# A change to a kernel

A Trainium2 kernel in Tile. Each change is traced through the code before it is run; then its result is given, and at the end why.

## The inputs

From the reference program:

~~~python
D_MODEL = 1024
BATCH = 1
SEQ = 1024
DEPTH = 2
DEC_BATCH = 8
DEC_SEQ = 8
PAST_LEN = 8192
PAGE_SIZE = 128
N_MIXERS = 2
N_A_LAYERS = (DEPTH + 1) // 2
N_B_LAYERS = DEPTH // 2
D_RNN = D_MODEL
RG_BLOCKS = 16
RG_BW = D_RNN // RG_BLOCKS
CONV_W = 4
RG_C = 8.0
GLA_HEADS = 4
GLA_DK = D_MODEL // 2
GLA_DV = D_MODEL
GLA_HK = GLA_DK // GLA_HEADS
GLA_HV = GLA_DV // GLA_HEADS
GLA_RANK = 16
GLA_TAU = 16.0
GLA_CHUNK = 64
GLA_IN = 2 * GLA_DK + 2 * GLA_DV + GLA_RANK
N_MEM = 256
XA_HEADS = 4
XA_HD = D_MODEL // XA_HEADS
D_FF = 4 * D_MODEL
EPS = 1e-6
kernel_name = "hybrid_rglru_gla_memxattn_step"
~~~

The reference program's inputs, by name, type and shape:

~~~text
x_prompt: float32 [1, 1024, 1024]
x_sample: float32 [8, 8, 1024]
mem_prompt: float32 [1, 256, 1024]
state_rglru_h: float32 [1, 8, 1024]
state_rglru_conv: float32 [1, 8, 3, 1024]
state_gla_S: float32 [1, 8, 4, 128, 256]
cache_mem_k: float32 [2, 8, 256, 4, 256]
cache_mem_v: float32 [2, 8, 256, 4, 256]
norm_mix_g: float32 [2, 1024]
norm_xa_g: float32 [2, 1024]
norm_mem_g: float32 [2, 1024]
norm_mlp_g: float32 [2, 1024]
final_norm_g: float32 [1024]
rg_w_in: float32 [1, 1024, 2048]
rg_conv_w: float32 [1, 4, 1024]
rg_conv_b: float32 [1, 1024]
rg_w_a: float32 [1, 16, 64, 64]
rg_b_a: float32 [1, 1024]
rg_w_x: float32 [1, 16, 64, 64]
rg_b_x: float32 [1, 1024]
rg_lambda: float32 [1, 1024]
rg_w_out: float32 [1, 1024, 1024]
gla_w_in: float32 [1, 1024, 3088]
gla_w_a2: float32 [1, 16, 512]
gla_b_a: float32 [1, 512]
gla_norm_g: float32 [1, 256]
gla_w_out: float32 [1, 1024, 1024]
xa_wq: float32 [2, 1024, 1024]
xa_wk: float32 [2, 1024, 1024]
xa_wv: float32 [2, 1024, 1024]
xa_wo: float32 [2, 1024, 1024]
mlp_w1: float32 [2, 1024, 4096]
mlp_w2: float32 [2, 4096, 1024]
~~~

## The kernel

This version passes the check below. Parts that the changes do not touch are left out, as marked.

~~~python
import types
from contextlib import ExitStack
import concourse.bass as bass
import concourse.tile as tile
from concourse import mybir
from concourse.masks import make_identity
F32 = mybir.dt.float32
R32 = mybir.dt.float32r
U8 = mybir.dt.uint8
AF = mybir.ActivationFunctionType
OP = mybir.AluOpType
AX = mybir.AxisListType
D = 1024
NK = D // 128
EPS = 1e-6
COL = [0, 384, 768]
WID = [384, 384, 320]
PRO = [384, 384, 256]
NC = len(COL)
TILES = [[(0, 0, 128), (1, 128, 128), (2, 256, 128)], [(3, 0, 128), (4, 128, 128), (5, 256, 128)],
         [(6, 0, 128), (7, 128, 128), (8, 256, 64)]]
PTILES = [[t for t in ts if t[2] == 128] for ts in TILES]
MAXW = max(WID)
V_MIX, V_XA, V_MEM, V_MLP, V_FIN = 0, 2, 4, 6, 8
V_CW, V_CB, V_BA, V_BX, V_LAM, V_H0, V_CS, V_GB, V_GN = 9, 13, 14, 15, 16, 17, 25, 49, 50
V_N = 51
UNITS = {"kv": 32, "rg": 24, "xa": 16, "ml": 64, "gl": 32}
def f32(ap):
    return ap.bitcast(F32)
def strided(ap, dims):
    return bass.AP(tensor=ap.tensor, offset=ap.offset, ap=[list(ap.ap[0])] + [list(d) for d in dims])
class Step:
    def __init__(self, tc, a, ctx):
        self.tc, self.nc, self.a, self.ctx = tc, tc.nc, a, ctx
        pool = lambda name, bufs=1, **kw: ctx.enter_context(tc.tile_pool(name=name, bufs=bufs, **kw))
# ... lines 36 to 51 left out
    def ps(self, tag, bufs):
        return self.pp.tile([128, 512], F32, name=tag, tag=tag, bufs=bufs)
    def pa(self):
        return self.ps("pa", 2)
    def pb(self):
        return self.ps("pb", 3)
    def pm(self):
        return self.ps("pm", 3)
    def small(self, tag, cols, bufs=4):
        return self.sp.tile([128, cols], F32, name=tag, tag=tag, bufs=bufs)
    def new_phase(self, name, more_raw=0):
        self.more_raw = more_raw
        self.phase_end += UNITS[name[:2]]
        if self.phase_stack is not None:
            self.phase_stack.close()
        self.phase_stack = ExitStack()
        self.ph = self.phase_stack.enter_context(self.tc.tile_pool(name=name, bufs=1))
    def t(self, tag, shape, dtype=F32, bufs=1):
        return self.ph.tile(shape, dtype, name=tag, tag=tag, bufs=bufs)
    def mm3(self, out, lh, ll, rh, rl, first, last):
        mm = self.nc.tensor.matmul
        mm(out, lh, rh, start=first, stop=False)
        mm(out, lh, rl, start=False, stop=False)
        self.last_mm = mm(out, ll, rh, start=False, stop=last)
    def unit_list(self):
        a, u = self.a, []
        def cols(w, c0):
            for half in range(2):
                u.append(("in", w[half * 512:half * 512 + 512, c0:c0 + 256].rearrange("(k p) m -> p k m", p=128)))
        def pair(w, c0, c1):
            for half in range(2):
                r = slice(half * 512, half * 512 + 512)
                u.append(("two", (w[r, c0:c0 + 128].rearrange("(k p) m -> p k m", p=128),
                                  w[r, c1:c1 + 128].rearrange("(k p) m -> p k m", p=128))))
        def rows(w, r0):
            for i in range(2):
                u.append(("out", w[r0 + i * 128:r0 + i * 128 + 128, :]))
# ... lines 89 to 111 left out
    RING = 4
    def pump(self, loads=None, also=None):
        nc = self.nc
        while True:
# ... lines 116 to 119 left out
            if n < len(self.units) and (own or more) and (loads is None or n < loads):
                self.raw_at[n] = "raw" if own else "more"
                if own:
                    raw = self.wp.tile([128, 1024], F32, name="raw", tag="raw", bufs=1)
# ... lines 124 to 143 left out
            if n < self.n_load and loads is None and (n < self.RING or n - self.RING in self.freed):
                raw = self.raws.pop(n)
                del self.raw_at[n]
                hi = self.wp.tile([128, 1024], R32, name="whi", tag="whi", bufs=self.RING)
                lo = self.wp.tile([128, 1024], R32, name="wlo", tag="wlo", bufs=self.RING)
# ... lines 149 to 158 left out
    def get(self):
        out = []
        self.pump()
        for _ in range(2):
            n = self.n_get
            assert n in self.ready, (n, self.n_split, self.n_load)
            hi, lo = self.ready.pop(n)
            out.append((n, hi, lo))
            self.n_get += 1
        return out
    def free(self, us):
        for n, _, _ in us:
            self.freed.add(n)
        self.pump()
    def between_halves(self):
        self.mid = [(n - 1, fn) for n, fn in self.mid]
        if self.mid and self.mid[0][0] <= 0:
            self.mid.pop(0)[1]()
    def pop(self):
        if self.pend:
            self.pend.pop(0)()
    def need(self, c, norm):
        while self.normed[c] != norm:
            assert self.pend, (c, norm)
            self.pop()
    def need_rstd(self, c, norm):
        while self.rstd_done[c] != norm:
            assert self.mid, (c, norm)
            self.mid.pop(0)[1]()
    def gemm_in(self, us, c, banks=None):
# ... lines 189 to 201 left out
        return p
    def gemm_tok(self, us, c, t0, tw, out):
        for half, (_, hi, lo) in enumerate(us):
            hv, lv = (t.rearrange("p (k m) -> p k m", k=4) for t in (hi, lo))
            for kk in range(4):
                k = half * 4 + kk
                xs = slice(t0, t0 + tw)
                mm = self.nc.tensor.matmul
                mm(out, self.xh[c][:, k, xs], hv[:, kk, :], start=k == 0, stop=False)
                mm(out, self.xh[c][:, k, xs], lv[:, kk, :], start=False, stop=False)
                mm(out, self.xl[c][:, k, xs], hv[:, kk, :], start=False, stop=k == 7)
    def gemm_out(self, us, hT, c, norm=None, last=False):
        nc, w = self.nc, WID[c]
        hh, hl = hT
        per = 512 // w
# ... lines 217 to 236 left out
    def queue_out(self, us, hT, c, norm):
        self.pend.append(lambda: self.gemm_out(us, hT, c, norm, c == NC - 1))
    def hidden(self):
        hh = self.hp.tile([128, 2, MAXW], R32, name="hh", tag="hh", bufs=2)
        hl = self.hp.tile([128, 2, MAXW], R32, name="hl", tag="hl", bufs=2)
        return hh, hl
    def norm_tile(self, c, m, norm):
        nc, w = self.nc, WID[c]
        x = self.x[c][:, m, :]
        if m == 0:
            self.acc[c] = self.sp.tile([128, MAXW], F32, name="acc", tag="acc", bufs=2)
            nc.scalar.activation(self.acc[c][:, :w], x, AF.Square)
        else:
            sq = self.sp.tile([128, MAXW], F32, name="sq", tag="sq", bufs=2)
# ... lines 251 to 260 left out
    def norm_end(self, c, norm):
        self.normed[c] = norm
        if norm != V_FIN:
            self.mid.append((2, lambda: self.rstd_sum(c, norm)))
        elif c == 0:
            self.mid.append((1, lambda: self.tok_sum(0)))
            self.last_pieces()
        elif c == NC - 1:
            self.rstd_sum(c, norm)
    def inv_rms(self, out, ms, rows, cols):
        nc = self.nc
        t = self.small("irms", 4)
        r, cs = out[:rows], slice(0, cols)
        nc.scalar.activation(t[:rows, cs], ms, AF.Ln, bias=self.eps[:rows, :])
        nc.scalar.activation(r, t[:rows, cs], AF.Exp, scale=-0.5)
        u = self.small("irms2", 4)
        nc.vector.scalar_tensor_tensor(u[:rows, cs], ms, EPS, r, op0=OP.add, op1=OP.mult)
        nc.vector.tensor_mul(u[:rows, cs], u[:rows, cs], r)
        nc.vector.tensor_scalar(u[:rows, cs], u[:rows, cs], -0.5, 1.5, op0=OP.mult, op1=OP.add)
        nc.vector.tensor_mul(r, r, u[:rows, cs])
    def rstd_sum(self, c, norm):
# ... lines 282 to 288 left out
        else:
            ah, al = (self.sp.tile([128, MAXW], R32, name=n, tag="sq", bufs=2)[:, :w] for n in ("ah", "al"))
# ... lines 291 to 296 left out
        u = self.sp.tile([128, MAXW], F32, name="nu", tag="acc", bufs=2)[:, :w]
# ... lines 298 to 306 left out
    def rstd_col(self, c, norm):
        nc = self.nc
        p = self.pm()
        for i, (j, t0, tw) in enumerate(TILES[c]):
            nc.tensor.matmul(p[:tw, i:i + 1], self.rstd[c][:, t0:t0 + tw], self.ident[:, 0:1], start=True, stop=True)
        j0, n = TILES[c][0][0], len(PTILES[c])
        nc.vector.tensor_copy(self.rtok[:, j0:j0 + n], p[:, 0:n])
        if c == NC - 1:
            nc.vector.tensor_copy(self.rtok[:64, 8:9], p[:64, n:n + 1])
        self.rstd_done[c] = norm
    def in_order(self, mm):
        if self.last_mm is not None:
            self.tc.add_manual_dep(mm.ins, self.last_mm.ins.name, mybir.DependencyInfo(
                mybir.DependencyClass.NoSync, mybir.DependencyReason.DATA), reason="order")
    def tok_sum(self, c):
        nc = self.nc
        p = self.pm()
        for i, (j, t0, tw) in enumerate(TILES[c]):
            mm = nc.tensor.matmul(p[:tw, i:i + 1], self.acc[c][:, t0:t0 + tw], self.ones, start=True, stop=True)
            if i == 0:
                self.in_order(mm)
        j0, n = TILES[c][0][0], len(PTILES[c])
        self.inv_rms(self.rtok[:, j0:j0 + n], p[:, 0:n], 128, n)
    def tok_row(self, c):
        nc, w = self.nc, WID[c]
        p = self.pm()
        for i, (j, t0, tw) in enumerate(TILES[c]):
            mm = nc.tensor.transpose(p[:, t0:t0 + tw], self.rtok[:tw, j:j + 1].to_broadcast([tw, 128]), self.ident[:tw, :tw])
            if i == 0:
                self.in_order(mm)
        nc.scalar.copy(self.rstd[c], p[:, :w])
    def on_pool(self, c, m):
        return c < 2 and m % (4, 2)[c] == 0
    def piece(self, c, m):
        nc, w = self.nc, WID[c]
        x = self.x[c][:, m, :]
        if self.on_pool(c, m):
            nc.gpsimd.tensor_mul(x, x, self.rstd[c])
        else:
            mul = nc.vector.scalar_tensor_tensor(x, x, self.vec[:, m, V_FIN:V_FIN + 1], self.rstd[c], op0=OP.mult, op1=OP.mult)
            if c == 1:
                self.tc.add_manual_dep(mul.ins, self.last_acc.ins.name, mybir.DependencyInfo(
                    mybir.DependencyClass.NoSync, mybir.DependencyReason.DATA), reason="order")
        if m % 2:
            nc.sync.dma_start(self.a.yT[:, m - 1:m + 1, COL[c]:COL[c] + w], self.x[c][:, m - 1:m + 1, :])
    def last_pieces(self):
        do = lambda m: lambda: self.piece(0, m)
        no = lambda: None
        first = [no, lambda: self.tok_row(0), no, do(0), do(1), do(2), do(4), do(3)]
        then = [do(5), no, do(6), no, lambda: self.tok_sum(1), do(7), lambda: self.tok_row(1), no]
        self.between = {(c, m): fn for c, fns in ((1, first), (2, then)) for m, fn in enumerate(fns)}
    def finish(self, c):
        for m in range(NK):
            self.piece(c, m)
            if m in (2, 3):
                self.piece(1, m + 4)
    def table(self, ins=None):
        load = self.nc.scalar.preload_act_table_set("natural_log_exp_and_others")
        if ins is not None:
            self.tc.add_manual_dep(load.ins, ins.ins.name, mybir.DependencyInfo(
                mybir.DependencyClass.NoSync, mybir.DependencyReason.DATA), reason="table")
    def consts(self):
        nc, a, cp = self.nc, self.a, self.cp
        self.ident = cp.tile([128, 128], F32, name="ident")
        make_identity(nc, self.ident)
        self.ones_r = cp.tile([128, 128], R32, name="ones_r")
# ... lines 373 to 375 left out
        self.eps = cp.tile([128, 1], F32, name="eps")
        nc.vector.memset(self.eps, EPS)
        self.rtok = cp.tile([128, 9], F32, name="rtok")
        self.vec = cp.tile([128, NK, V_N], F32, name="vec")
        nc.sync.dma_start(self.vec, a.vec)
        self.table()
        self.x = [self.xp.tile([128, NK, WID[c]], F32, name=f"x{c}") for c in range(NC)]
        self.xh = [self.xp.tile([128, NK, WID[c]], R32, name=f"xh{c}") for c in range(NC)]
        self.xl = [self.xp.tile([128, NK, WID[c]], R32, name=f"xl{c}") for c in range(NC)]
        self.rstd = [self.xp.tile([128, WID[c]], F32, name=f"rstd{c}") for c in range(NC)]
        self.acc = [None] * NC
    def mem_kv(self):
# ... lines 388 to 395 left out
        def parts(l, k):
            g = self.vec[:, k, V_MEM + l:V_MEM + l + 1]
            h = hi[l][:, k, :256]
            nc.scalar.activation(h, memT[:, k, :], AF.Copy, scale=g)
            nc.vector.scalar_tensor_tensor(lo[l][:, k, :256], memT[:, k, :], g, f32(h), op0=OP.mult, op1=OP.subtract)
        for k in range(NK):
            parts(0, k)
        acc = self.sp.tile([128, MAXW], F32, name="acc", tag="acc", bufs=2)[:, :256]
        nc.scalar.activation(acc, memT[:, 0, :], AF.Square)
        for k in range(1, NK):
            sq = self.sp.tile([128, MAXW], F32, name="sq", tag="sq", bufs=2)[:, :256]
# ... lines 407 to 410 left out
        def mem_rms():
            p = self.pm()
            for mt in range(2):
                nc.tensor.matmul(p[:, mt:mt + 1], acc[:, mt * 128:mt * 128 + 128], self.ones, start=True, stop=True)
            self.inv_rms(rs, p[:, 0:2], 128, 2)
            p = self.pm()
            for mt in range(2):
                nc.tensor.transpose(p[:, mt * 128:mt * 128 + 128], rs[:, mt:mt + 1].to_broadcast([128, 128]), self.ident)
            nc.scalar.copy(rsb, p[:, :256])
        tiles = [(c, m) for c in range(NC) for m in range(NK)]
        def fill(n, cs=NC - 1):
            for _ in range(n):
                if not tiles or tiles[0][0] >= cs:
                    break
                c, m = tiles.pop(0)
                if m == 4 and c + 1 < NC:
                    self.load_x(c + 1)
                self.norm_tile(c, m, V_MIX)
                if m == NK - 1:
                    self.norm_end(c, V_MIX)
        n = 0
        for l in range(2):
            for is_v in range(2):
                for h in range(4):
                    us = self.get()
                    if n == 0:
                        self.load_x(0)
                    ps = self.pb if n % 2 else self.pa
                    p = [ps(), ps()]
                    for half, (_, wh, wl) in enumerate(us):
                        hv, lv = (t.rearrange("p (k m) -> p k m", k=4) for t in (wh, wl))
                        for m in range(2):
                            sl = slice(m * 128, m * 128 + 128)
                            for kk in range(4):
                                first, last = half == 0 and kk == 0, half == 1 and kk == 3
                                xh, xl = hi[l][:, half * 4 + kk, :256], lo[l][:, half * 4 + kk, :256]
                                o = p[m][:, :256]
                                if is_v:
                                    mm = nc.tensor.matmul
                                    mm(o, xh[:, sl], hv[:, kk, :], start=first, stop=False)
                                    mm(o, xh[:, sl], lv[:, kk, :], start=False, stop=False)
                                    mm(o, xl[:, sl], hv[:, kk, :], start=False, stop=last)
                                else:
                                    self.mm3(o, hv[:, kk, sl], lv[:, kk, sl], xh, xl, first, last)
                    self.free(us)
                    if n == 0:
                        mem_rms()
                    s = self.hp.tile([128, 2, MAXW], F32, name="kvo", tag="hl" if n % 2 else "hh", bufs=2)[:, :, :256]
                    for m in range(2):
                        if is_v:
                            nc.scalar.activation(s[:, m, :], p[m][:, :256], AF.Copy, scale=rs[:, m:m + 1])
                        else:
                            nc.vector.tensor_mul(s[:, m, :], p[m][:, :256], rsb)
                    nc.gpsimd.dma_start((a.mem_v if is_v else a.mem_kT)[l, h].rearrange("(t p) c -> p t c", p=128), s)
                    n += 1
                    if l == 0:
# ... lines 467 to 470 left out
    def load_x(self, c):
        nc, a = self.nc, self.a
        for m in range(0, NK, 4):
            nc.sync.dma_start(self.x[c][:, m:m + 4, :], a.xT[:, m:m + 4, COL[c]:COL[c] + WID[c]])
    def rg_consts(self):
        nc = self.nc
        lam = self.vec[:, :, V_LAM]
        t = lambda n: self.cp.tile([128, 8], F32, name=n)
# ... lines 479 to 495 left out
    def rg_gate_w(self, g):
        nc, a = self.nc, self.a
        hi = self.t("gwh", [128, 2, 2, 128], R32)
        lo = self.t("gwl", [128, 2, 2, 128], R32)
        for f in range(2):
            raw = self.sp.tile([128, MAXW], F32, name="gw", tag="sq", bufs=2)
            w = raw[:, :256].rearrange("p (q j) -> p q j", q=2)
            nc.gpsimd.memset(raw[:, :256], 0.0)
            for q, src in enumerate((a.rg_w_a[0], a.rg_w_x[0])):
                for s in range(2):
                    nc.sync.dma_start(w[s * 64:s * 64 + 64, q, s * 64:s * 64 + 64], src[4 * g + 2 * f + s])
            nc.scalar.copy(hi[:, f], w)
            nc.vector.tensor_sub(lo[:, f], w, f32(hi[:, f]))
        return hi, lo
    def rg(self, next_norm):
# ... lines 511 to 515 left out
        def Y(us, us_o, g, c):
# ... lines 517 to 524 left out
            if (g, c) == (3, NC - 1):
                self.table(gelu)
            nc.vector.tensor_mul(z, z, xc.pop(c)[:, :, :w])
            hT = self.hidden()
            nc.scalar.copy(hT[0][:, :, :w], z)
            nc.vector.tensor_sub(hT[1][:, :, :w], z, f32(hT[0][:, :, :w]))
            self.queue_out(us_o, hT, c, next_norm if g == 3 else None)
        def X(us, g, c):
            self.need(c, V_MIX)
# ... lines 534 to 540 left out
            for f in range(2):
                ff = 2 * g + f
                s = self.t("xs", [128, 3 + MAXW], F32, 2)
                if c == 0:
                    nc.vector.memset(s[:, 0:3], 0.0)
                else:
                    nc.gpsimd.tensor_copy(s[:, 0:3], halo[:, f, :])
                nc.vector.tensor_mul(s[:, 3:3 + pw], p[f][:, :pw], self.rstd[c][:, :pw])
                nc.gpsimd.tensor_copy(halo[:, f, :], s[:, pw:pw + 3])
                parts = [(lambda j, s=s: s[:, j:j + pw], xc[c][:, f, :pw])]
                if c == NC - 1:
                    sv = s[:, 259:347].rearrange("p (b t) -> p b t", b=8)
                    nc.gpsimd.tensor_copy(sv[:, :, 0:3], self.vec[:, ff, V_CS:V_CS + 24].rearrange("p (b j) -> p b j", b=8))
                    nc.vector.tensor_mul(sv[:, :, 3:11], p[f][:, 256:320].rearrange("p (b t) -> p b t", b=8),
                                         self.rstd[c][:, 256:320].rearrange("p (b t) -> p b t", b=8))
                    parts.append((lambda j, sv=sv: sv[:, :, j:j + 8], xc[c][:, f, 256:320].rearrange("p (b t) -> p b t", b=8)))
                    nc.gpsimd.tensor_copy(self.stage[:, ff, 0:24].rearrange("p (b j) -> p b j", b=8), sv[:, :, 8:11])
                    nc.gpsimd.tensor_copy(self.stage[:, ff, 24:27], s[:, 256:259])
                todo.append((ff, parts))
            for ff, parts in todo:
                for src, dst in parts:
                    nc.vector.tensor_scalar(dst, src(0), self.vec[:, ff, V_CW:V_CW + 1], self.vec[:, ff, V_CB:V_CB + 1],
                                            op0=OP.mult, op1=OP.add)
                    for j in range(1, 4):
                        nc.vector.scalar_tensor_tensor(dst, src(j), self.vec[:, ff, V_CW + j:V_CW + j + 1], dst,
                                                       op0=OP.mult, op1=OP.add)
            ch = self.t("xch", [128, 2, MAXW], R32, 1)
            cl = self.t("xcl", [128, 2, MAXW], R32, 1)
            nc.scalar.copy(ch[:, :, :w], xc[c][:, :, :w])
            nc.vector.tensor_sub(cl[:, :, :w], xc[c][:, :, :w], f32(ch[:, :, :w]))
            xcs[c] = (ch, cl)
        def G(gw, g, c):
            w = WID[c]
            gh, gl = gw
            ch, cl = xcs.pop(c)
            h = xc[c][:, :, :w]
            r, i, e = (self.t(n, [128, 2, MAXW])[:, :, :w] for n in ("rt", "it", "et"))
            for f in range(2):
                for d, q, v in ((r, 0, V_BA), (i, 1, V_BX)):
                    p = self.pm()
                    self.mm3(p[:, :w], gh[:, f, q, :], gl[:, f, q, :], ch[:, f, :w], cl[:, f, :w], True, True)
                    nc.scalar.activation(d[:, f], p[:, :w], AF.Sigmoid, bias=self.vec[:, 2 * g + f, v:v + 1])
            nc.vector.tensor_mul(i, i, h)
            for f in range(2):
                sc = slice(2 * g + f, 2 * g + f + 1)
                nc.scalar.activation(e[:, f], r[:, f], AF.Exp, scale=self.m8[:, sc])
                nc.scalar.activation(r[:, f], r[:, f], AF.Tanh, scale=self.p8[:, sc])
# ... lines 588 to 599 left out
            for f in range(2):
                ff = 2 * g + f
                nc.vector.tensor_tensor_scan(h[:, f], e[:, f], i[:, f], 0.0 if c == 0 else self.hl_prev[:, ff:ff + 1],
                                             OP.mult, OP.add)
            if c < NC - 1:
                nc.gpsimd.tensor_copy(self.hl_prev[:, 2 * g:2 * g + 2], h[:, :, PRO[c] - 1])
            else:
                st = self.stage[:, 2 * g:2 * g + 2, :]
                nc.gpsimd.tensor_copy(st[:, :, 35], h[:, :, 255])
                nc.gpsimd.tensor_copy(st[:, :, 27:35], h[:, :, 256:320].rearrange("p f (b t) -> p f b t", b=8)[:, :, :, 7])
        for g in range(4):
            self.pop()
            us_x = self.get()
            us_o = []
            X(us_x, g, 0)
            gw = self.rg_gate_w(g)
            self.pop()
            X(us_x, g, 1)
            self.pop()
            G(gw, g, 0)
            us_y = self.get()
# ... lines 621 to 626 left out
            Y(us_y, us_o, g, 2)
        nc.gpsimd.dma_start(a.rg_state, self.stage)
    def mlp(self, l, next_norm):
        nc = self.nc
        norm = V_MLP + l
        self.new_phase(f"mlp{l}", 1)
        self.wide_out = True
        for g in range(16):
            if g == 15:
                self.wide_out = False
            ua = ub = None
            outs = []
            for c in range(NC):
# ... lines 640 to 651 left out
                nc.scalar.activation(r, r, AF.Square)
                nc.scalar.copy(hh[:, :, :w], r)
                nc.vector.tensor_sub(hl[:, :, :w], r, f32(hh[:, :, :w]))
                self.pop()
                if c == 0:
                    ub = self.get()
                self.queue_out(ub, (hh, hl), c, next_norm if g == 15 else None)
    def xattn(self, l, next_norm):
        nc, a = self.nc, self.a
        norm = V_XA + l
        self.new_phase(f"xa{l}")
        qs = self.t("qs", [128, 2, 8, 32])
        nc.gpsimd.memset(qs, 0.0)
        st = {}
        def split(ch, cl, src):
            nc.scalar.copy(ch, src)
            nc.vector.tensor_sub(cl, src, f32(ch))
        def load(src, tag="kvt", bufs=8):
            t = self.t(tag, [128, 2, 256], F32, bufs)
            nc.sync.dma_start(t, src.rearrange("(t p) c -> p t c", p=128))
            return t
        def load_split(src, tag):
            raw = load(src, "kvr", 1)
            hi = self.t(tag + "h", [128, 2, 256], R32)
            lo = self.t(tag + "l", [128, 2, 256], R32)
            split(hi, lo, raw)
            return hi, lo
        def Q(h, c):
# ... lines 680 to 687 left out
            for f in range(2):
                nc.vector.scalar_tensor_tensor(q[:, f, :], p[f][:, :pw], 1.0 / 16.0, self.rstd[c][:, :pw],
                                               op0=OP.mult, op1=OP.mult)
                if c == NC - 1:
                    v8 = lambda ap: ap.rearrange("p (b t) -> p b t", b=8)
                    nc.vector.scalar_tensor_tensor(qs[:, f, :, 0:8], v8(p[f][:, 256:320]), 1.0 / 16.0,
                                                   v8(self.rstd[c][:, 256:320]), op0=OP.mult, op1=OP.mult)
            qh = self.t("qh", [128, 2, MAXW], R32)[:, :, :pw]
            ql = self.t("ql", [128, 2, MAXW], R32)[:, :, :pw]
            split(qh, ql, q)
            st["q"] = (qh, ql)
        def softmax(p, out):
            mx = self.small("mx", 2)
            sm = self.small("smx", 2)
            n = out.shape[1]
            pv = p[:, :n * 256].rearrange("p (t m) -> p t m", t=n)
            nc.vector.tensor_reduce(mx[:, :n], pv, AX.X, OP.max, negate=True)
            for t in range(n):
                nc.scalar.activation(out[:, t, :], pv[:, t, :], AF.Exp, bias=mx[:, t:t + 1], accum_out=sm[:, t:t + 1])
            nc.vector.reciprocal(sm[:, :n], sm[:, :n])
            for t in range(n):
                nc.vector.tensor_scalar(out[:, t, :], out[:, t, :], sm[:, t:t + 1], None, op0=OP.mult)
        def scores(h, c):
# ... lines 711 to 713 left out
            P = self.t("P", [128, 3, 256])
            for b in range(0, n, 2):
                p = self.pm()
                for t in range(b, min(b + 2, n)):
                    o = p[:, (t - b) * 256:(t - b) * 256 + 256]
                    ts = slice(t * 128, t * 128 + 128)
                    for dt in range(2):
                        mm = nc.tensor.matmul
                        mm(o, qh[:, dt, ts], kh[:, dt, :], start=dt == 0, stop=False)
                        mm(o, qh[:, dt, ts], kl[:, dt, :], start=False, stop=False)
                        mm(o, ql[:, dt, ts], kh[:, dt, :], start=False, stop=dt == 1)
                softmax(p, P[:, b:min(b + 2, n), :])
            st["P", c] = P
        def p_trans(h, c):
            P = st.pop(("P", c))
            pw = PRO[c]
            hh, hl = self.hidden()
            for mt in range(2):
                p = self.pm()
                for t in range(pw // 128):
                    nc.tensor.transpose(p[:, t * 128:t * 128 + 128], P[:, t, mt * 128:mt * 128 + 128], self.ident)
                split(hh[:, mt, :pw], hl[:, mt, :pw], p[:, :pw])
            st["PT"] = (hh, hl)
        def p_v(h, c):
            pw = PRO[c]
            ph_, pl = st.pop("PT")
            vh, vl = st["v"]
            hT = self.hidden()
            for dt in range(2):
                p = self.pm()
                ds = slice(dt * 128, dt * 128 + 128)
                for mt in range(2):
                    self.mm3(p[:, :pw], vh[:, mt, ds], vl[:, mt, ds], ph_[:, mt, :pw], pl[:, mt, :pw], mt == 0, mt == 1)
                split(hT[0][:, dt, :pw], hT[1][:, dt, :pw], p[:, :pw])
            return hT
        def eight(cache, h):
            return [load(cache[l, b, h]) for b in range(8)]
        def dots(out, lhs, rhs):
            for o in range(2):
                for s in range(2):
                    for i in range(4):
                        nc.tensor.matmul(out[i * 32:i * 32 + 32, o * 256:o * 256 + 256], lhs(o, s, i),
                                         rhs[o * 4 + i][:, s, :], start=s == 0, stop=s == 1)
        def turn(src):
            p = self.pm()
            for s in range(2):
                for o in range(2):
                    nc.tensor.transpose(p[:, s * 256 + o * 128:s * 256 + o * 128 + 128], src[:, o, s * 128:s * 128 + 128],
                                        self.ident)
            return p.rearrange("p (s o c) -> p s o c", s=2, o=2)
        def sample_s(h, keys):
            st["s"] = self.pb()
            dots(st["s"], lambda o, s, i: qs[:, s, o * 4 + i, :], keys)
        def sample_p(h):
            P = self.t("P", [128, 3, 256])[:, 0:2, :]
            softmax(st.pop("s"), P)
            return P
        def sample_v(h, P, vals, hT):
            p = turn(P)
            pt = self.t("pt", [128, 2, 2, 128])
            nc.scalar.copy(pt, p)
            so = self.pb()
            dots(so, lambda o, s, i: pt[:, s, o, i * 32:i * 32 + 32], vals)
            ot = self.t("q", [128, 2, MAXW])[:, :, 0:256]
            nc.vector.tensor_copy(ot, so.rearrange("p (a b) -> p a b", a=2))
            p = turn(ot)
            for s in range(2):
                view = lambda t: t[:, s, 256:320].rearrange("p (o i t) -> p o i t", o=2, i=4)
                split(view(hT[0]), view(hT[1]), p[:, s].rearrange("p o (i c) -> p o i c", i=4)[:, :, :, 0:8])
# ... lines 783 to 785 left out
        Q(0, 0)
        self.pop()
        scores(0, 0)
        for n, (h, c) in enumerate(items):
            if c == 0:
                st["v"] = load_split(a.mem_v[l, h], "v")
                uo = None
            nxt = items[n + 1] if n + 1 < len(items) else None
            tail = c == NC - 1
            if c == NC - 2:
                keys = eight(a.cache_kT, h)
            if nxt:
                self.need(nxt[1], norm)
                Q(*nxt)
            p_trans(h, c)
            if tail:
                sample_s(h, keys)
                vals = eight(a.cache_v, h)
                P = sample_p(h)
            else:
                self.pop()
            hT = p_v(h, c)
            if nxt:
                if nxt[1] == 0:
                    st["k"] = load_split(a.mem_kT[l, nxt[0]], "k")
                scores(*nxt)
            if tail:
                sample_v(h, P, vals, hT)
                self.pop()
            if uo is None:
                uo = self.get()
            self.queue_out(uo, hT, c, next_norm if h == 3 else None)
    def gla(self, next_norm):
        nc, a = self.nc, self.a
        norm = V_MIX + 1
        self.new_phase("gla")
        w_in = a.gla_w_in[0]
        one = self.t("one", [128, 128])
        nc.gpsimd.memset(one, 1.0)
        smask8 = self.t("smask8", [128, 64])
        nc.gpsimd.memset(smask8, 1.0)
        nc.gpsimd.memset(smask8.rearrange("p (n t) -> p n t", t=8)[:, :, 0], 0.0)
        tri = self.t("tt", [128, MAXW], F32, 2)[:, :128]
        nc.gpsimd.affine_select(tri, one, pattern=[[1, 128]], compare_op=OP.is_ge, fill=0.0, base=0, channel_multiplier=-1)
        pmask = self.t("pmask", [128, 128], U8)
        nc.gpsimd.tensor_copy(pmask, tri)
        blk = self.t("blk", [64, 8])
        nc.gpsimd.affine_select(blk, one[:64, :8], pattern=[[-8, 8]], compare_op=OP.is_ge, fill=0.0, base=0, channel_multiplier=1)
        nc.gpsimd.affine_select(blk, blk, pattern=[[8, 8]], compare_op=OP.is_ge, fill=0.0, base=7, channel_multiplier=-1)
        tri8 = self.t("ki", [128, MAXW])[:64, :64]
        nc.gpsimd.tensor_mul(tri8.rearrange("p (b t) -> p b t", b=8), tri[:64, :64].rearrange("p (b t) -> p b t", b=8),
                             blk[:, :, None].to_broadcast([64, 8, 8]))
        smk = self.t("smk", [64, 64], U8)
        nc.gpsimd.tensor_copy(smk, tri8)
        atts = [self.t(f"att{i}", [128, 128]) for i in range(3)]
        att8 = self.t("att8", [64, 64])
        for t in atts + [att8]:
            nc.gpsimd.memset(t, 0.0)
        qm = self.t("qm", [128, 8, 32])
        nc.gpsimd.memset(qm, 0.0)
        awr = self.t("tt", [128, MAXW], F32, 2)[:, :128].rearrange("p (k m) -> p k m", k=NK)
        nc.sync.dma_start(awr, w_in[:, 3072:3088].rearrange("(k p) m -> p k m", p=128))
        awp = self.t("gt", [128, 2, MAXW], R32).rearrange("p f t -> p (f t)").rearrange("p (k m) -> p k m", k=NK)
        av = awp.rearrange("p k (r m) -> p k r m", r=3)
        wide = awr[:, :, None, :].to_broadcast([128, NK, 3, 16])
        nc.scalar.copy(av[:, :, :, 0:16], wide)
        nc.vector.tensor_sub(av[:, :, :, 16:32], wide, f32(av[:, :, :, 0:16]))
        vo = [self.t(f"vo{j}", [128, 256]) for j in range(9)]
        aT, Z, S, s0s = {}, {}, {}, {}
        ss = self.t("oss", [128, 9])
        ro = self.t("oro", [128, 9])
        def a_lo(c):
            w = WID[c]
            p = self.pm()
            for k in range(NK):
                nc.tensor.matmul(p[:96, :w], awp[:, k, :], self.xh[c][:, k, :], start=k == 0, stop=False)
                nc.tensor.matmul(p[:96, :w], awp[:, k, :], self.xl[c][:, k, :], start=False, stop=k == NK - 1)
            self.need_rstd(c, norm)
            tag = "sq" if c < 2 else "acc"
            aT[c] = self.sp.tile([128, MAXW], R32, name="aT", tag=tag, bufs=2)[:96, :w]
            t = self.t("tt", [128, MAXW], F32, 2)[:96, :w]
            nc.vector.tensor_mul(t, p[:96, :w], self.rstd[c][:96, :])
            nc.scalar.copy(aT[c], t)
            nc.vector.tensor_sub(aT[c][32:64, :], t[32:64, :], f32(aT[c][32:64, :]))
        def z_chain(h, c):
            w = WID[c]
            if c == 0:
                raw = self.t("wa2r", [96, 128])
                for i in range(6):
                    nc.sync.dma_start(raw[i * 16:i * 16 + 16, :], a.gla_w_a2[0, :, h * 128:h * 128 + 128])
                Z["w"] = wa2 = self.t("wa2", [96, 128], R32)
                nc.scalar.copy(wa2, raw)
                nc.vector.tensor_sub(wa2[64:96, :], raw[64:96, :], f32(wa2[64:96, :]))
            wa2 = Z["w"]
            p = self.pm()
            nc.tensor.matmul(p[:, :w], wa2, aT[c], start=True, stop=True)
            gb = self.vec[:, h, V_GB:V_GB + 1]
            t = self.t("tt", [128, MAXW], F32, 2)[:, :w]
            e = [self.t("qi", [128, MAXW]), self.t("ki", [128, MAXW]), self.t("ke", [128, MAXW])]
            m = e[1][:, :w]
            bc = self.t("tt", [128, MAXW], F32, 2)[:, :w]
            nc.scalar.activation(t, p[:, :w], AF.Abs, bias=gb)
            nc.scalar.activation(t, t, AF.Exp, scale=-1.0)
            nc.scalar.activation(t, t, AF.Ln, bias=1.0)
            nc.vector.tensor_scalar(m, p[:, :w], gb, 0.0, op0=OP.add, op1=OP.min)
            nc.vector.tensor_sub(m, m, t)
            pw = PRO[c]
            for t0 in range(0, pw, 128):
                nc.vector.tensor_tensor_scan(bc[:, t0:t0 + 128], one, m[:, t0:t0 + 128], 0.0, OP.mult, OP.add)
            if c == NC - 1:
                nc.vector.tensor_tensor_scan(bc[:, pw:], smask8, m[:, pw:], 0.0, OP.mult, OP.add)
            eg = self.t("eg", [128, 16], F32, 2)
            d = self.t("tt", [128, MAXW], F32, 2)
            n = pw // 128
            bv = bc[:, :pw].rearrange("p (n t) -> p n t", t=128)
            view = lambda ap: ap[:, :pw].rearrange("p (n t) -> p n t", t=128)
            nc.scalar.activation(eg[:, 0:n], bv[:, :, 63], AF.Exp, scale=1.0 / 16.0)
            nc.scalar.activation(eg[:, 4:4 + n], bv[:, :, 127], AF.Exp, scale=1.0 / 16.0)
            nc.vector.tensor_sub(view(d), bv, bv[:, :, 63:64].to_broadcast([128, n, 128]))
            nc.scalar.activation(e[0][:, :pw], d[:, :pw], AF.Exp, scale=1.0 / 16.0)
            nc.scalar.activation(e[1][:, :pw], d[:, :pw], AF.Exp, scale=-1.0 / 16.0)
            d = self.t("tt", [128, MAXW], F32, 2)
            nc.vector.tensor_sub(view(d), bv[:, :, 127:128].to_broadcast([128, n, 128]), bv)
            if c == NC - 1:
                sv = bc[:, pw:w].rearrange("p (n t) -> p n t", t=8)
                nc.vector.tensor_sub(d[:, pw:w].rearrange("p (n t) -> p n t", t=8), sv[:, :, 7:8].to_broadcast([128, 8, 8]), sv)
                nc.scalar.activation(eg[:, 8:16], sv[:, :, 7], AF.Exp, scale=1.0 / 16.0)
                nc.scalar.activation(e[0][:, pw:w], bc[:, pw:w], AF.Exp, scale=1.0 / 16.0)
                nc.scalar.activation(e[1][:, pw:w], bc[:, pw:w], AF.Exp, scale=-1.0 / 16.0)
            nc.scalar.activation(e[2][:, :w], d[:, :w], AF.Exp, scale=1.0 / 16.0)
            Z[c] = (*e, eg)
        def V(us, h, c):
            def out(j, tw, p):
                self.need_rstd(c, norm)
                nc.scalar.activation(vo[j][:tw, :], p[:tw, :256], AF.Copy, scale=self.rtok[:tw, j:j + 1])
            last = None
            for j, t0, tw in TILES[c]:
                p = self.pa()
                self.gemm_tok(us, c, t0, tw, p[:tw, :256])
                self.between_halves()
                if last:
                    out(*last)
                last = j, tw, p
            out(*last)
            if c == NC - 1:
                self.free(us)
        def QK(us, h, c):
            w = WID[c]
            p = self.gemm_in(us, c, self.pb)
            if c == NC - 1:
                self.free(us)
            qi, ki, ke, _ = Z[c]
            t = self.t("tt", [128, MAXW], F32, 2)[:, :w]
            nc.vector.scalar_tensor_tensor(t, p[0][:, :w], 128.0 ** -0.5, self.rstd[c], op0=OP.mult, op1=OP.mult)
            nc.vector.tensor_mul(qi[:, :w], qi[:, :w], t)
            t = self.t("tt", [128, MAXW], F32, 2)[:, :w]
            nc.vector.tensor_mul(t, p[1][:, :w], self.rstd[c])
            nc.vector.tensor_mul(ki[:, :w], ki[:, :w], t)
            nc.vector.tensor_mul(ke[:, :w], ke[:, :w], t)
        def core_a(h, c):
            qi, ki, ke, _ = Z[c]
            pk, p = self.pm(), self.pm()
            kT = self.t("kT", [128, MAXW]).rearrange("p (i m) -> p i m", i=3)
            for i, (j, t0, tw) in enumerate(TILES[c]):
                nc.tensor.transpose(pk[:tw, i * 128:i * 128 + 128], ke[:, t0:t0 + tw], self.ident)
            for i, (j, t0, tw) in enumerate(TILES[c]):
                nc.tensor.matmul(p[:tw, i * 128:i * 128 + tw], ki[:, t0:t0 + tw], qi[:, t0:t0 + tw], start=True, stop=True)
            for i, (j, t0, tw) in enumerate(TILES[c]):
                nc.scalar.copy(kT[:tw, i, :], pk[:tw, i * 128:i * 128 + 128])
                nc.vector.copy_predicated(att8 if j == 8 else atts[i], smk if j == 8 else pmask, p[:tw, i * 128:i * 128 + tw])
            pw = PRO[c]
            qh = self.t("qih", [128, MAXW], R32)
            ql = self.t("qil", [128, MAXW], R32)
            nc.scalar.copy(qh[:, :pw], qi[:, :pw])
            nc.vector.tensor_sub(ql[:, :pw], qi[:, :pw], f32(qh[:, :pw]))
            if c == NC - 1:
                nc.gpsimd.tensor_copy(strided(qm[:, 0, 0:1], [[128, 2], [40, 4], [1, 8]]),
                                      qi[:, 256:320].rearrange("p (g b t) -> p g b t", g=2, b=4))
            return kT, qh, ql
        def o_done(j, tw, p):
            nc.vector.tensor_copy(vo[j][:tw, :], p[:tw, :256])
            nc.scalar.activation(p[:tw, :256], p[:tw, :256], AF.Square, accum_out=ss[:tw, j:j + 1])
        def load_s0(h, b):
            s0 = self.t("s0", [128, 2, 256], F32, 4)
            nc.sync.dma_start(s0, a.state_gla_S[0, :, h].rearrange("(g b) k v -> b k g v", g=2)[b])
            s0s[b] = s0
        def states(c, kT):
            eg, out = Z[c][3], []
            for i, (j, t0, tw) in enumerate(PTILES[c]):
                if i % 2 == 0:
                    bank = self.pb()
                kv = bank[:, i % 2 * 256:i % 2 * 256 + 256]
                nc.tensor.matmul(kv, kT[:, i, :], vo[j], start=True, stop=True)
                if (c, i) == (0, 0):
                    S["cur"] = self.t("S", [128, 256])
                    nc.vector.tensor_copy(S["cur"], kv)
                    out.append(None)
                    continue
                st = S["cur"]
                sh, sl = self.t("Sh", [128, 256], R32, 2), self.t("Sl", [128, 256], R32, 2)
                nc.scalar.activation(sh, st, AF.Copy, scale=eg[:, i:i + 1])
                nc.vector.scalar_tensor_tensor(sl, st, eg[:, i:i + 1], f32(sh), op0=OP.mult, op1=OP.subtract)
                nc.vector.scalar_tensor_tensor(st, st, eg[:, 4 + i:5 + i], kv, op0=OP.mult, op1=OP.add)
                out.append((sh, sl))
            return out
        def core_b(h, c, kT, qh, ql, sts):
            eg = Z.pop(c)[3]
            mm = nc.tensor.matmul
            for i, (j, t0, tw) in enumerate(PTILES[c]):
                p = self.pm()
                o, ts = p[:, :256], slice(t0, t0 + 128)
                mm(o, atts[i], vo[j], start=True, stop=sts[i] is None)
                if sts[i] is not None:
                    sh, sl = sts[i]
                    mm(o, qh[:, ts], sh, start=False, stop=False)
                    mm(o, ql[:, ts], sh, start=False, stop=False)
                    mm(o, qh[:, ts], sl, start=False, stop=True)
                o_done(j, tw, p)
            if c == NC - 1:
                nc.gpsimd.dma_start(a.S_prompt[0, 0, h], S.pop("cur"))
                po = self.pm()
                mm(po[:64, :256], att8, vo[8][:64, :], start=True, stop=False)
                for b in range(4):
                    for i in range(2):
                        mm(po[i * 32:i * 32 + 32, :256], qm[:, b + 4 * i, :], s0s[b][:, i, :], start=False, stop=b == 3)
                for b in range(4):
                    s0 = s0s.pop(b)
                    km = self.t("km", [64, 2, 128], F32, 2)
                    nc.vector.tensor_mul(km, kT[:64, 2:3, :].to_broadcast([64, 2, 128]),
                                         blk[:, b::4, None].to_broadcast([64, 2, 128]))
                    p = self.pb()
                    for i in range(2):
                        mm(p[:, i * 256:i * 256 + 256], km[:, i, :], vo[8][:64, :], start=True, stop=True)
                    for i in range(2):
                        nc.vector.scalar_tensor_tensor(s0[:, i, :], s0[:, i, :], eg[:, 8 + b + 4 * i:9 + b + 4 * i],
                                                       p[:, i * 256:i * 256 + 256], op0=OP.mult, op1=OP.add)
                    nc.gpsimd.dma_start(a.S_sample[0, :, h].rearrange("(g b) k v -> b k g v", g=2)[b], s0)
                o_done(8, 64, po)
        def G(us, h, c):
            w = WID[c]
            p = self.gemm_in(us, c)
            if c == NC - 1:
                self.free(us)
            gt = self.t("gt", [128, 2, MAXW])
            for f in range(2):
                nc.vector.tensor_mul(gt[:, f, :w], p[f][:, :w], self.rstd[c])
                sg = self.t("tt", [128, MAXW], F32, 2)[:, :w]
                nc.scalar.activation(sg, gt[:, f, :w], AF.Exp, scale=-1.0)
                nc.scalar.activation(sg, sg, AF.Ln, bias=1.0)
                nc.scalar.activation(sg, sg, AF.Exp, scale=-1.0)
                nc.vector.tensor_mul(gt[:, f, :w], gt[:, f, :w], sg)
            return gt
        def gate(c):
            j0 = TILES[c][0][0]
            n = len(PTILES[c])
            nc.vector.tensor_scalar(ss[:, j0:j0 + n], ss[:, j0:j0 + n], 1.0 / 256.0, None, op0=OP.mult)
            self.inv_rms(ro[:, j0:j0 + n], ss[:, j0:j0 + n], 128, n)
            if c == NC - 1:
                nc.vector.tensor_scalar(ss[:64, 8:9], ss[:64, 8:9], 1.0 / 256.0, None, op0=OP.mult)
                self.inv_rms(ro[:64, 8:9], ss[:64, 8:9], 64, 1)
            for j, t0, tw in TILES[c]:
                nc.scalar.activation(vo[j][:tw], vo[j][:tw], AF.Copy, scale=ro[:tw, j:j + 1])
        def T(us_o, h, c, gt):
            w = WID[c]
            hT = self.hidden()
            for dt in range(2):
                p = self.pm()
                for j, t0, tw in TILES[c]:
                    nc.tensor.transpose(p[:, t0:t0 + tw], vo[j][:tw, dt * 128:dt * 128 + 128], self.ident[:tw, :tw])
                gn = self.vec[:, dt, V_GN:V_GN + 1]
                z = gt[:, dt, :w]
                nc.vector.scalar_tensor_tensor(z, p[:, :w], gn, z, op0=OP.mult, op1=OP.mult)
                nc.scalar.copy(hT[0][:, dt, :w], z)
                nc.vector.tensor_sub(hT[1][:, dt, :w], z, f32(hT[0][:, dt, :w]))
            self.queue_out(us_o, hT, c, next_norm if h == 3 else None)
        for h in range(4):
            us = self.get()
            for c in range(NC):
                self.need(c, norm)
                V(us, h, c)
                self.pop()
            if h == 0:
                for c in range(NC):
# ... lines 1069 to 1073 left out
            for c in range(NC):
# ... lines 1075 to 1085 left out
                if c == NC - 1:
                    uo.extend(self.get())
                    self.pop()
                sts = states(c, core[0])
                gt = G(ug, h, c)
                core_b(h, c, *core, sts)
                gate(c)
                if c == NC - 1:
                    self.pop()
            T(uo, h, NC - 1, gt)
    def run(self):
# ... lines 1097 to 1106 left out
        while self.pend:
            self.pop()
        assert not self.mid
        self.phase_stack.close()
def hybrid_step(tc, a):
    with ExitStack() as ctx:
        Step(tc, a, ctx).run()
_OUTS = [('yT', (128, 8, 1088)), ('mem_kT', (2, 4, 256, 256)), ('mem_v', (2, 4, 256, 256)), ('rg_state', (128, 8, 36)),
         ('S_prompt', (1, 1, 4, 128, 256)), ('S_sample', (1, 8, 4, 128, 256))]
_AS_IS = ['state_gla_S', 'rg_w_in', 'rg_w_a', 'rg_w_x', 'rg_w_out', 'gla_w_in', 'gla_w_a2', 'gla_w_out',
          'xa_wq', 'xa_wk', 'xa_wv', 'xa_wo', 'mlp_w1', 'mlp_w2']
def _rows(a):
    import numpy as np
    return np.ascontiguousarray(a.T.reshape(8, 128, -1).transpose(1, 0, 2))
# ... lines 1121 to 1134 left out
def collect(r):
    import numpy as np
    c = np.ascontiguousarray
    y = r['yT'].transpose(2, 1, 0).reshape(1088, D)
    st = r['rg_state'].transpose(2, 1, 0).reshape(36, D)
    return (c(y[:1024]).reshape(1, 1024, D), c(y[1024:]).reshape(8, 8, D),
            c(r['mem_kT'].transpose(0, 3, 1, 2)).reshape(2, 1, 256, 4, 256),
            c(r['mem_v'].transpose(0, 2, 1, 3)).reshape(2, 1, 256, 4, 256),
            c(st[35:36]).reshape(1, 1, D), c(st[24:27]).reshape(1, 1, 3, D), r['S_prompt'],
            c(st[27:35]).reshape(1, 8, D), c(st[0:24]).reshape(1, 8, 3, D), r['S_sample'])
def build(nc, ins):
    args = {}
    for name, a in ins.items():
        args[name] = nc.dram_tensor("in_" + name, a.shape, mybir.dt.from_np(a.dtype), kind="ExternalInput").ap()
    for name, shape in _OUTS:
        args[name] = nc.dram_tensor("out_" + name, shape, F32, kind="ExternalOutput").ap()
    with tile.TileContext(nc) as tc:
        hybrid_step(tc, types.SimpleNamespace(**args))
def kernel(**inputs):
    import concourse.bacc as _bacc
    from concourse.bass_utils import run_bass_kernel_spmd as _run
    arrays = arrange(inputs)
    nc = _bacc.Bacc("TRN2", target_bir_lowering=False, num_devices=1)
    build(nc, arrays)
    r = _run(nc, [{"in_" + k: v for k, v in arrays.items()}], core_ids=[0])
    return collect({name: r.results[0]["out_" + name] for name, _ in _OUTS})
~~~

## The check

Each version is built for the chip and then run in the instruction-level simulator with its race detector on. The run must end, and the outputs must be finite and agree with the reference within bounds. A version can fail by a data race, a semaphore race, a deadlock, NaN or inf, wrong values, a read of memory that it has not written, or a refusal by the build. The simulator fills memory that was never written with NaN and refuses most reads of bytes that still belong to an earlier tile. Tile gives a tile its slot at its first write; tiles of one tag take their slots in the order in which the code first writes them, while other ready work may be reordered; a deadlock over slots is found when the kernel is built. The race detector takes semaphore waits and drains, with what follows from them, as order. Queue order serves between TensorE's matmuls and transposes, except in the row-tile case below; on another engine it does not order a compute instruction's write after an earlier compute instruction's read, whatever the distance. It also counts as data races, when nothing orders them, two engines on one PSUM bank and 32-partition quadrant, reads included; two matmuls from different row tiles of one tiling mode into one bank and quadrant; and two Pool instructions in which different Q7 cores both read or both write the same 16 partitions, the cores being counted from each operand's start partition. A wait on an engine's compute instruction covers its earlier compute instructions. Most reads of SBUF or PSUM bytes last written under another tensor's name are refused, padding included.

## Change 1, to the kernel above

~~~diff
--- before.py
+++ after.py
@@ -820,8 +820,9 @@
         norm = V_MIX + 1
         self.new_phase("gla")
         w_in = a.gla_w_in[0]
-        one = self.t("one", [128, 128])
-        nc.gpsimd.memset(one, 1.0)
+        one1 = self.t("one", [128, 1])
+        nc.gpsimd.memset(one1, 1.0)
+        one = one1.to_broadcast([128, 128])
         smask8 = self.t("smask8", [128, 64])
         nc.gpsimd.memset(smask8, 1.0)
         nc.gpsimd.memset(smask8.rearrange("p (n t) -> p n t", t=8)[:, :, 0], 0.0)
@@ -841,6 +842,15 @@
         att8 = self.t("att8", [64, 64])
         for t in atts + [att8]:
             nc.gpsimd.memset(t, 0.0)
+        bm = self.t("bm", [96, 4])
+        spread = self.t("spread", [64, 2, 96], R32)
+        nc.gpsimd.memset(f32(spread), 0.0)
+        for i in range(2):
+            for r, n in ((0, 0), (1, 1), (2, 0)):
+                nc.vector.tensor_copy(spread[i * 32:i * 32 + 32, n, r * 32:r * 32 + 32], self.ident[0:32, 0:32] if i == 0 else
+                                      self.ident[32:64, 32:64])
+        for r in range(3):
+            nc.vector.tensor_copy(bm[r * 32:r * 32 + 32, :], blk[0:32, 0:4])
         qm = self.t("qm", [128, 8, 32])
         nc.gpsimd.memset(qm, 0.0)
         awr = self.t("tt", [128, MAXW], F32, 2)[:, :128].rearrange("p (k m) -> p k m", k=NK)
@@ -870,7 +880,7 @@
         def z_chain(h, c):
             w = WID[c]
             if c == 0:
-                raw = self.t("wa2r", [96, 128])
+                raw = self.t("tt", [128, MAXW], F32, 2)[:96, :128]
                 for i in range(6):
                     nc.sync.dma_start(raw[i * 16:i * 16 + 16, :], a.gla_w_a2[0, :, h * 128:h * 128 + 128])
                 Z["w"] = wa2 = self.t("wa2", [96, 128], R32)
@@ -946,12 +956,19 @@
             qi, ki, ke, _ = Z[c]
             pk, p = self.pm(), self.pm()
             kT = self.t("kT", [128, MAXW]).rearrange("p (i m) -> p i m", i=3)
-            for i, (j, t0, tw) in enumerate(TILES[c]):
+            for i, (j, t0, tw) in enumerate(PTILES[c]):
                 nc.tensor.transpose(pk[:tw, i * 128:i * 128 + 128], ke[:, t0:t0 + tw], self.ident)
+            if c == NC - 1:
+                k3 = self.t("tt", [128, MAXW], F32, 2)[:, :192]
+                nc.vector.tensor_copy(k3.rearrange("p (g r t) -> p g r t", g=2, r=3),
+                                      ke[:, 256:320].rearrange("p (g t) -> p g t", g=2)[:, :, None, :].to_broadcast([128, 2, 3, 32]))
+                for g in range(2):
+                    nc.tensor.transpose(pk[:96, 256 + g * 128:384 + g * 128], k3[:, g * 96:g * 96 + 96], self.ident)
             for i, (j, t0, tw) in enumerate(TILES[c]):
                 nc.tensor.matmul(p[:tw, i * 128:i * 128 + tw], ki[:, t0:t0 + tw], qi[:, t0:t0 + tw], start=True, stop=True)
             for i, (j, t0, tw) in enumerate(TILES[c]):
-                nc.scalar.copy(kT[:tw, i, :], pk[:tw, i * 128:i * 128 + 128])
+                if j < 8:
+                    nc.scalar.copy(kT[:tw, i, :], pk[:tw, i * 128:i * 128 + 128])
                 nc.vector.copy_predicated(att8 if j == 8 else atts[i], smk if j == 8 else pmask, p[:tw, i * 128:i * 128 + tw])
             pw = PRO[c]
             qh = self.t("qih", [128, MAXW], R32)
@@ -961,6 +978,23 @@
             if c == NC - 1:
                 nc.gpsimd.tensor_copy(strided(qm[:, 0, 0:1], [[128, 2], [40, 4], [1, 8]]),
                                       qi[:, 256:320].rearrange("p (g b t) -> p g b t", g=2, b=4))
+                ks = self.t("ke", [128, MAXW], R32)[:96, :256]
+                nc.scalar.copy(ks, pk[:96, 256:512])
+                nc.vector.tensor_sub(ks[64:96, :], pk[64:96, 256:512], f32(ks[64:96, :]))
+                vh = self.t("Sh", [128, 256], R32, 2)[:64, :]
+                vl = self.t("Sl", [128, 256], R32, 2)[:64, :]
+                nc.scalar.copy(vh, vo[8][:64, :])
+                nc.vector.tensor_sub(vl, vo[8][:64, :], f32(vh))
+                p = [self.pm(), self.pb()]
+                for g in range(2):
+                    r = slice(g * 32, g * 32 + 32)
+                    o = p[g][:96, :256]
+                    nc.tensor.matmul(o, spread[r, 0, :], vh[r, :], start=True, stop=False)
+                    nc.tensor.matmul(o, spread[r, 1, :], vl[r, :], start=False, stop=True)
+                vs = [self.t(n, [128, MAXW], R32)[:96, :256] for n in ("ki", "qi")]
+                for g in range(2):
+                    nc.scalar.copy(vs[g], p[g][:96, :256])
+                Z["s"] = ks, vs
             return kT, qh, ql
         def o_done(j, tw, p):
             nc.vector.tensor_copy(vo[j][:tw, :], p[:tw, :256])
@@ -1005,17 +1039,17 @@
                 nc.gpsimd.dma_start(a.S_prompt[0, 0, h], S.pop("cur"))
                 po = self.pm()
                 mm(po[:64, :256], att8, vo[8][:64, :], start=True, stop=False)
+                ks, vs = Z.pop("s")
                 for b in range(4):
                     for i in range(2):
                         mm(po[i * 32:i * 32 + 32, :256], qm[:, b + 4 * i, :], s0s[b][:, i, :], start=False, stop=b == 3)
                 for b in range(4):
                     s0 = s0s.pop(b)
-                    km = self.t("km", [64, 2, 128], F32, 2)
-                    nc.vector.tensor_mul(km, kT[:64, 2:3, :].to_broadcast([64, 2, 128]),
-                                         blk[:, b::4, None].to_broadcast([64, 2, 128]))
+                    km = self.t("km", [96, 2, 128], R32, 2)
+                    nc.vector.tensor_scalar(km, f32(ks).rearrange("p (g k) -> p g k", g=2), bm[:, b:b + 1], None, op0=OP.mult)
                     p = self.pb()
                     for i in range(2):
-                        mm(p[:, i * 256:i * 256 + 256], km[:, i, :], vo[8][:64, :], start=True, stop=True)
+                        mm(p[:, i * 256:i * 256 + 256], km[:, i, :], vs[i], start=True, stop=True)
                     for i in range(2):
                         nc.vector.scalar_tensor_tensor(s0[:, i, :], s0[:, i, :], eg[:, 8 + b + 4 * i:9 + b + 4 * i],
                                                        p[:, i * 256:i * 256 + 256], op0=OP.mult, op1=OP.add)
~~~

### Trace

1. Hunks in order.
- H1: `one` becomes a `[128,1]` tile read through `to_broadcast([128,128])`; readers are two `affine_select` and the `tensor_tensor_scan`.
- H2: new `bm` `[96,4]` F32 and `spread` `[64,2,96]` R32; a Pool memset through `f32(spread)`, six DVE copies from `ident`, three from `blk`.
- H3: `raw` moves from tag `wa2r` to tag `tt` (2 slots).
- H4: for c=2 the third transpose is replaced by `k3` (tag `tt`) and two transposes into `pk[:96, 256:512]`; `kT[:, 2, :]` is no longer written.
- H5: new tiles `ks` (tag `ke`, 1 slot), `vh`/`vl` (tags `Sh`/`Sl`, 2 slots), `vs` (tags `ki`, `qi`, 1 slot each); PSUM `pm` and `pb`; four matmuls.
- H6: `km` becomes `[96,2,128]` R32 built from `ks` and `bm`; its matmul reads `vs[i]`.

The caller lines 1069 to 1085 and `gemm_in` are left out.

2. H1. The memset fills the single element per partition before any read. The readers see a free step of 0 on an input, and every value is 1.0, so `tri`, `blk` and the scan compute as before. On Pool the input and output start at partition 0 in both `affine_select` calls, so the cores map the same way. On step-0 inputs to these two instructions the Trainium skill does not say; a small build risk is carried forward.

3. H2, contents. `spread[i*32+p, 0]` holds identity in column blocks r=0 and r=2, `spread[.., 1]` in block r=1; the memset covers all 192 elements, so zero blocks are written. `blk[p,b]=1` for 8b ≤ p ≤ 8b+7; `bm[r*32+p, b]=blk[p,b]` for b<4, with all 96 rows written. The `bm` copies move from partition 0 to 0, 32 and 64, each 32 wide and quadrant aligned, with one SBUF input each.

4. H2, dtype. Is an R32 matmul operand with a float32 writer legal? `spread` is the stationary operand of an R32 matmul, and part of its bytes come from `nc.gpsimd.memset(f32(spread), 0.0)`. Every printed write to an R32 tile of the passing kernel goes through its R32 view, and in the printed lines `f32` views are only read. Whether the build demands an R32 producer, the Trainium skill does not say. Numerically 0.0 is exact. This stays open as a possible refusal.

5. H3, slots of `tt`. Setup order: `tri` (slot A), `awr` (B), `a_lo`'s `t` three times, each waiting for the readers of the tile two back. `tri` is read by `pmask` and `tri8` in setup. In `z_chain`, c=0: `raw`, `t`, `bc`, `d`, `d`. `bc` needs the slot of `raw`, whose readers are the copy and the subtraction into `wa2`; neither needs `bc`. The first `d` takes the slot of `t`, freed by `tensor_sub(m, m, t)`. The second `d` is written from `bv` while `bc` lives, and takes the first `d`'s slot after two Exp reads. Six DMAs fill rows 0 to 95 before the read. No cycle arises.

6. H4. `k3` is written from `ke[:, 256:320]` after `QK` has finished with both its `t` tiles; columns g*96+r*32+t hold token g*32+t three times, all 192 written. The transposes give `pk[:96, 256:384]` and `pk[:96, 384:512]`, inside one 512-column bank beside columns 0:256. The Trainium skill, "PSUM — Partial Sum Buffer", states that `first_mm` clears bits and leaves data, so packed transposes keep each other's output. Remaining readers of `kT`: `states` reads i=0,1 for c=2, and H6 removes the read of index 2.

7. H5, tag `ke`. Does `ks` wait on something that waits on it? The old `ke` is read by two transposes and the `k3` copy, all earlier and independent of `ks`. `ks` rows 0:64 are the high part, rows 64:96 the low part. ScalarE and VectorE both read `pk`; the subtraction depends on the copy through `f32(ks[64:96, :])`, and Tile serialises two engines on one bank of a tile. The subtraction has one PSUM and one SBUF input, both from partition 64.

8. Tags `ki` and `qi`. Old `ki` is read by the score matmuls; old `qi` by those, by `qh`, `ql` and the `qm` copy, all traced before `vs`. These release without `vs`. The new tiles live until the last `km` matmul of `core_b(h,2)`. The next writers of these tags are in `z_chain(h+1,0)`. In the passing code the one-slot tags already force `z_chain` of a chunk to follow `core_a` of the previous chunk; whether `z_chain(h+1,0)` is traced before `core_b(h,2)` sits in omitted lines. The printed tail shows only `self.pop()` between `uo.extend` and `states`. If traced earlier, its `e` writes would wait for `core_b`, and `tt`/`pm` tiles it holds could block `G`; the printed lines show no such call.

9. Tags `Sh`/`Sl` for c=2. Order: two tiles from `states(1)`, `vh`, then two from `states(2)`. `vh` needs the first `Sh` of c=1 released by `core_b(h,1)`, traced in the previous trip. `states(2)` i=0 takes the other slot, i=1 takes `vh`'s after the spread matmuls. Those matmuls need a `pm` and a `pb` slot: `pm` is held by `pk` and `p` plus a third, and `pb` by a `QK` bank and the two banks of `states(1)`, already read. Both are free in time. `vo[8][:64]` was written by `V`, and `o_done(8)` overwrites it only later.

10. Row tiles. g=0 uses operand partitions 0:32, g=1 uses 32:64, both operands alike, which matches what the Trainium skill, "TensorE: Matmul & The Clock Gate", requires of the tile position. Two row tiles of one tiling mode must not write one bank and quadrant with nothing to order them; `p = [self.pm(), self.pb()]` gives each its own tile and tag. Both matmuls of one g share a row tile, so queue order serves. Slot reuse: the earlier and later users of each bank are separated by a ScalarE or VectorE read, hence a semaphore. Output M=96, N=256, start at partition 0, `start=True` first. Legality of a 32-row R32 matmul with 96 columns is not stated in the skill; the kernel has R32 with K=96 (`wa2`) and M=96 (`awp`), not K=32.

11. Values. `vs[g]` rows are vh, vl, vh of tokens g*32..g*32+31; the products with identity pass R32 values unchanged. `ks` rows are kh, kh, kl. The K=96 contraction gives kh·vh + kh·vl + kl·vh. Batch b+4i owns tokens 8b+32i..+7, which is group g=i, local rows 8b..8b+7, as `bm[:, b]` selects. b=0,i=0: tokens 0–7; b=3,i=1: tokens 56–63, batch 7, matching `eg[:, 8+b+4*i]` and `s0[:, i, :]`. The result is `[128, 256]` per i in halves of one bank, each a closed group.

12. Space per partition. Added: `spread` 768 B, `bm` about 32 B. Removed: 480 B or more from `one`, 512 B from `wa2r`. `km` keeps 1024 B per slot. The net is a small decrease; PSUM tags are unchanged.

13. Weighing. No race, unwritten read, slot cycle or wrong index follows from the printed lines. Open points are build legality (steps 2, 4, 10) and the omitted call order (step 8); of these the float32 memset into an R32 operand ranks first. None is certain. The riskiest new access is the pair of row-tile matmuls, closed by `p = [self.pm(), self.pb()]`. The forecast is a pass, with refusal by the build as the main alternative.

Verdict before the run: it passes the check (chance of passing: 57 in 100).

### Result

The version passed the check. It also gave the right result on a Trainium2 chip.

## Why change 1 passed

A near version failed with a data race:

~~~text
PsumBankConflict: PSUM bank conflict (core 0): PE WRITE(pm_15001) and the earlier PE WRITE(pm_15001) both use PSUM bank 4, partitions 0-31, and nothing orders them: the earlier instruction is PE instruction #9571 and engine PE is only synchronized with PE instructions through #9558. PSUM collision: two Tensor Engine matmuls from different row tiles (stationary operands at SBUF partitions 0 and 32, tiling mode 32x128) write the same PSUM bank quadrant (partitions 0-95 and 0-95) without ordering. The PE array runs different row tiles of one tiling mode concurrently; on trn2 this is NRT error 1004 (PSUM_COLLISION) at 4 or more fp32 columns per matmul and silently wrong sums at 1-2 columns.
[cut]
~~~

From that version to this one:

~~~diff
--- before.py
+++ after.py
@@ -986,13 +986,13 @@
                 nc.scalar.copy(vh, vo[8][:64, :])
                 nc.vector.tensor_sub(vl, vo[8][:64, :], f32(vh))
-                p = self.pm()
+                p = [self.pm(), self.pb()]
                 for g in range(2):
                     r = slice(g * 32, g * 32 + 32)
-                    o = p[:96, g * 256:g * 256 + 256]
+                    o = p[g][:96, :256]
                     nc.tensor.matmul(o, spread[r, 0, :], vh[r, :], start=True, stop=False)
                     nc.tensor.matmul(o, spread[r, 1, :], vl[r, :], start=False, stop=True)
                 vs = [self.t(n, [128, MAXW], R32)[:96, :256] for n in ("ki", "qi")]
                 for g in range(2):
-                    nc.scalar.copy(vs[g], p[:96, g * 256:g * 256 + 256])
+                    nc.scalar.copy(vs[g], p[g][:96, :256])
                 Z["s"] = ks, vs
             return kT, qh, ql
~~~

The sharpest risk is the four `spread` matmuls. With `r = slice(g * 32, g * 32 + 32)`, g=0 reads its operands from partitions 0 to 31 and g=1 from 32 to 63: two row tiles, each writing PSUM partitions 0 to 95. The Trainium skill, "PSUM — Partial Sum Buffer", says different row tiles must not write one bank at the same time, and queue order does not separate them.

The near version wrote `p[:96, g * 256:g * 256 + 256]` of a single `self.pm()` tile: disjoint columns, one bank. The message matches: both writes are to `pm_15001`, bank 4, stationary operands at partitions 0 and 32, outputs 0-95. Instruction #9571 is likely a g=0 matmul. Message and skill page agree that the collision is real on trn2.

`p = [self.pm(), self.pb()]` gives each row tile its own live tile, hence its own bank; the two matmuls of one g share a row tile, where queue order serves.

The values hold because `ks` rows are high, high, low and `vs` rows high, low, high, so the 96-row contraction drops only low times low, as `mm3` does, and `bm[:, b:b + 1]` selects rows 8b to 8b+7 of each 32-row block.

The trace in hindsight. Step 10 decided it: it identified the two row tiles and closed the bank conflict with `p = [self.pm(), self.pb()]`, the line the near version lacked. Step 9 miscounts: `PTILES[1]` has three entries and none is `(0, 0)`, so `states(1)` makes three `Sh`/`Sl` pairs, not two. The third already takes the slot of the first, so `vh` waits for the second to be released by `core_b(h, 1)`, not the first. The conclusion that no slot cycle arises still holds. The pass settles the open build doubts for this kernel: step-0 inputs (step 2), the float32 memset into `spread` (step 4), the 32-row R32 matmul with 96 columns (step 10), and the slot order of `ki` and `qi` (step 8). Steps 8 and 9 rested on the left-out caller lines and on `gemm_in`; step 9 assumed the `QK` banks were already read without flagging that dependence.

To carry over. When a change adds matmuls whose operands start at different 32-partition offsets, check that each row tile writes its own PSUM tile; disjoint columns of one bank do not separate them.
